# A change to a kernel

A Trainium2 kernel in raw Bass. Each change is traced through the code before it is run; then its result is given, and at the end why.

## The inputs

From the reference program:

~~~python
D_MODEL = 1024
BATCH = 1
SEQ = 256
DEPTH = 2
N_MIXERS = 2
N_CONV_LAYERS = (DEPTH + 1) // 2
N_ATTN_LAYERS = DEPTH // 2
D_FF = 2816
CONV_WIDTH = 3
HEAD_DIM = 64
N_HEADS = D_MODEL // HEAD_DIM
DILATION_GROUPS = ((128, 1), (512, 4), (2048, 16))
N_GROUPS = len(DILATION_GROUPS)
BLOCK = 128
N_BUCKETS = 32
MAX_EXACT = N_BUCKETS // 2
MAX_DISTANCE = 2048
RMS_EPS = 1e-6
NEG_INF = -1e30
DEPTH_2 = 1
RET_HEADS = 4
RET_DK = 128
RET_DV = D_MODEL // RET_HEADS
GDN_HEADS = 4
GDN_DK = 128
GDN_DV = D_MODEL // GDN_HEADS
CHUNK = 64
CONV_K = 4
N_GROUPS_2 = 4
EXPERTS_PER_GROUP = 4
TOP_K = 2
D_FF_EXPERT = 512
ROPE_BASE = 10000.0
NORM_EPS = 1e-6
L2_EPS = 1e-6
N_MOD = 6
RET_QK = RET_HEADS * RET_DK
RET_V = RET_HEADS * RET_DV
GDN_QK = GDN_HEADS * GDN_DK
GDN_V = GDN_HEADS * GDN_DV
IN_WIDTHS = (RET_QK, RET_QK, RET_V, RET_V, GDN_QK, GDN_QK, GDN_V, GDN_V, GDN_HEADS, GDN_HEADS, D_MODEL, D_MODEL)
D_IN = sum(IN_WIDTHS)
F32 = jnp.float32
_drawn_inputs = setup_inputs
def setup_inputs(seed=0):
    out = dict(first_inputs(seed))
    for name, value in second_inputs(seed + 1).items():
        if name != "x":
            out[name + "_2"] = value
    return out
def setup_inputs(seed=0):
    import zlib
    import numpy as np
    out = dict(_drawn_inputs(seed))
    spreads = {}
    factors = {'attn_q_gain': 7.848,
     'attn_k_gain': 7.566,
     'mod_b_2': 4.138,
     'norm_mix_w_2': 8.0,
     'gdn_a_log_2': 4.455,
     'gdn_dt_bias_2': 3.543,
     'gdn_norm_w_2': 8.0,
     'norm_ffn_w_2': 8.0,
     'b_group_2': 8.0,
     'b_router_2': 33.427}
    for name, (base, spread) in spreads.items():
        noise = np.random.default_rng([zlib.crc32(name.encode()), seed]).standard_normal(out[name].shape)
        drawn = base * np.exp(spread * noise) if base else spread * noise
        out[name] = jnp.asarray(drawn.astype(out[name].dtype))
    for name, factor in factors.items():
        out[name] = (out[name] * factor).astype(out[name].dtype)
    return out
~~~

## The kernel

This version passes the check below. Parts that the changes do not touch are left out, as marked.

~~~python
from contextlib import ExitStack
import numpy as np
import concourse.bass as bass
from concourse import mybir
F32 = mybir.dt.float32
F32R = mybir.dt.float32r
U32 = mybir.dt.uint32
ALU = mybir.AluOpType
ACT = mybir.ActivationFunctionType
AX_X = mybir.AxisListType.X
P = 128
T = 256
TT = T // P
D = 1024
KT = D // P
# ... lines 16 to 22 left out
HEADS, DH = 16, 64
ATT_G = 3
DILATION = ((128, 1), (512, 4), (2048, 16))
BUCKETS = 32
RH, DK, DV = 4, 128, 256
# ... lines 28 to 32 left out
RAW = 6
SPLIT = 4
# ... lines 35 to 37 left out
U0 = {}
# ... lines 39 to 42 left out
    U0[_name] = _at
    _at += _n
COL = {}
_at = 0
for _name, _n in (("ffn1", 16), ("mix", 16), ("ffn2", 16), ("conv", 24), ("nmix2", 8), ("nffn2", 8), ("c", 8),
                  ("qgain", 3), ("kgain", 3)):
    COL[_name] = _at
    _at += _n
ROWS_A = _at
for _name, _n in (("modb", 48), ("taps", 64)):
    COL[_name] = _at
# ... lines 54 to 59 left out
          ("gz0", GZ), ("gz1", GZ + 512), ("gb0", GATE_B), ("gb1", GATE_B + 512),
          ("rg0", RG), ("rg1", RG + 512), ("ga0", GATE_A), ("ga1", GATE_A + 512))
# ... lines 62 to 68 stand in the diff
        ORDER = {
            "start_pool": (("eps_set", 1), ("ones_set", 1), ("zero_set", 1), ("gd_pad", 2), ("gx_zeroed", 2), ("back_ready", 2)),
# ... lines 71 to 78 left out
                           ("gd_off1", 2), ("gd_u_copy1", 2), ("ret_dec0", 4), ("ret_dec1", 4), ("gd_vnew", 2), ("ret_rstd0", 1),
                           ("ret_y0", 4), ("go_rstd0", 1), ("go_y0", 4), ("ret_rstd1", 1), ("ret_y1", 4), ("go_rstd1", 1), ("go_y1", 4)),
# ... lines 81 to 88 stand in the diff
            "landed_f": (("x_loaded0", 16), ("table_first", 16)),
            "landed_g": (("x_loaded1", 16), ("table_rest", 96)),
# ... lines 91 to 102 left out
        def S(name):
            name = COUNTER.get(name, name)
            if name not in sems:
                sems[name] = ctx.enter_context(nc.semaphore(name))
            return sems[name]
        def sb(name, shape, dt=F32, scope=ctx):
            return scope.enter_context(nc.sbuf_tensor(name, shape, dt))
# ... lines 110 to 118 left out
        xT_hi, xT_lo = xT[:, :, 0, :], xT[:, :, 1, :]
# ... lines 120 to 126 left out
        ps = ctx.enter_context(nc.psum_tensor("ps", [P, 8, 512], F32))
# ... lines 128 to 132 left out
        bias_vec = nc.dram_tensor("bias_by_distance", (ATT_G * HEADS, DIST), F32, kind="Internal")
# ... lines 134 to 159 left out
        with ExitStack() as sc:
            qT = sb("qT", [P, ATT_G, KT, T], F32, sc)
            kT = sb("kT", [P, ATT_G, KT, T], F32, sc)
            vt = sb("vt", [P, ATT_G, TT, D], F32, sc)
            with ExitStack() as s2:
                qnorm1 = sb("qnorm1", [P, TT, 512], F32, s2)
                hss = sb("hss", [P, TT * 8], F32, s2)
# ... lines 167 to 175 stand in the diff
                arec = sb("arec", [P, TT, HEADS], F32, s2)
        part = [w16[:, i * 1024:i * 1024 + 1024].rearrange("p (t n) -> p t n", t=TT) for i in range(4)]
        stage, sqr, qnorm = part[0:2], part[2], [part[3], qnorm1]
# ... lines 179 to 234 left out
                xtok = sb("xtok", [P, TT, D], F32, s2)
# ... lines 236 to 260 left out
            before = sb("before", [P, TT, EXPERTS], F32, sc)
# ... lines 262 to 272 left out
        ident = sb("ident", [P, P])
        ones = sb("ones", [P, P])
        mirror = sb("mirror", [P, P])
# ... lines 276 to 287 left out
        def load_unit(sp, u, halves):
            if u >= RAW:
                sp.wait_ge(S("pair_used"), u - RAW + 1)
            for dst, src in halves:
                sp.dma_start(dst, src).then_inc(S(f"raw_loaded{u % RAW}"), 16)
        def load_first_unit(sp, halves):
            for half, sem in zip(halves, ("first_loaded", "raw_loaded0")):
# ... lines 295 to 305 left out
        def round_unit(act, u):
# ... lines 307 to 311 left out
            nc.scalar.activation(hi[u % SPLIT][:, :], raw[u % RAW][:, :], ACT.Copy).then_inc(S("hi_ready"), 1)
# ... lines 313 to 319 left out
        def round_first_unit(act, half):
            act.wait_ge(S("raw_loaded0" if half else "first_loaded"), 32)
            nc.scalar.activation(hi[0][:, HALF[half]], raw[0][:, HALF[half]], ACT.Copy).then_inc(S("hi_ready" if half else "first_hi"), 1)
            done.add(("a", 0))
        def split_first_unit(dve, half):
            dve.wait_ge(S("hi_ready" if half else "first_hi"), 1 + (0 if half else AT["first_hi"]))
            nc.vector.tensor_tensor(lo[0][:, HALF[half]], raw[0][:, HALF[half]], hi[0][:, HALF[half]].bitcast(F32),
                                    ALU.subtract).then_inc(S("lo_ready" if half else "first_lo"), 1)
# ... lines 328 to 332 left out
        def warm(n, bank):
            for _ in range(n):
                nc.tensor.matmul(ps[:, bank, 0:P], ones[:, :], ones[:, :], start=True, stop=True, skip_group_check=True)
        def product(dst, w_hi, w_lo, x_hi, x_lo, start, stop):
            nc.tensor.matmul(dst, w_hi, x_hi, start=start, stop=False, skip_group_check=True)
            nc.tensor.matmul(dst, w_hi, x_lo, start=False, stop=False, skip_group_check=True)
            return nc.tensor.matmul(dst, w_lo, x_hi, start=False, stop=stop, skip_group_check=True)
        def unit_parts(u):
            return hi[u % SPLIT][:, :], lo[u % RAW][:, :]
        def out_products(u, o_hi, o_lo, k0, first, last, order):
            w_hi, w_lo = (x.rearrange("p (k n) -> p k n", k=2) for x in unit_parts(u))
            for k, t in order:
                for n in range(2):
                    ts, ns = slice(t * P, t * P + P), slice(n * 512, n * 512 + 512)
# ... lines 347 to 353 left out
        def out_pair(pe, u, parts, turn_first):
            for i, (o_hi, o_lo, k0, ready) in enumerate(parts):
                ready()
# ... lines 357 to 360 left out
            out_products(u, o_hi, o_lo, k0, False, False, [(0, 1), (1, 1)]).then_inc(S("pair_used"), 1)
            o_hi, o_lo, k0, _ = parts[1]
# ... lines 363 to 375 stand in the diff
            for t in range(TT):
                last = tok_products(u, half, banks[t], t)
            last.then_inc(S("pair_used"), 1)
        def early_units(pe, u, n, turn_second, wait_half=None, bank_free=lambda: None, turn_at=(1, 5)):
            for t in range(TT):
                for i in range(2):
# ... lines 382 to 385 left out
                    w_hi, w_lo = (x.rearrange("p (k n) -> p k n", k=KT) for x in unit_parts(u + i))
                    ts = slice(t * P, t * P + P)
# ... lines 388 to 403 left out
        def early_copy_act(act, stage, tmp, t):
            for i in range(2):
                wait_early(act, stage, t, i)
                nc.scalar.activation(tmp[:, t, i, :], ps[:, 2 * t + i, 0:T], ACT.Copy).then_inc(S("early_copy"), 1)
# ... lines 408 to 416 left out
        def feat_unit(pe, u, bank):
            pe_wait_unit(pe, u)
            w_hi, w_lo = (x.rearrange("p (k n) -> p k n", k=KT) for x in unit_parts(u))
# ... lines 420 to 425 left out
        def halves_k(u, src, nk):
            dst = raw[u % RAW][:, :].rearrange("p (k n) -> p k n", k=nk)
            return [(dst[:, 0:nk // 2, :], src[:, 0:nk // 2, :]), (dst[:, nk // 2:nk, :], src[:, nk // 2:nk, :])]
        def root_act(act):
            nc.scalar.activation(root[:, :], eps[:, :], ACT.Sqrt)
        def norm_act(act, n, t):
# ... lines 432 to 437 left out
            nc.scalar.activation(rms[:, t:t + 1], ssq[:, t:t + 1], ACT.Sqrt, bias=eps[:, 0:1], scale=1.0 / D).then_inc(S("norm_rms"), 1)
# ... lines 439 to 465 left out
        def turn_act(act, n, t, scale, shift=None):
            ts, q = slice(t * P, t * P + P), turned_together(n)
            for k in range(KT):
                if k % q == 0:
                    act.wait_ge(S("turned"), TURN_AT["turned", n] + (KT * t + k) // q + 1)
                if n in BY_VALUE:
                    nc.scalar.activation(val[:, k, ts], turn_place(n, t, k), ACT.Identity, scale=scale[:, k:k + 1],
                                         bias=shift[:, k:k + 1]).then_inc(S("turned_val"), 1)
                else:
                    nc.scalar.activation(xT_hi[:, k, ts], turn_place(n, t, k), ACT.Identity, scale=scale[:, k:k + 1],
                                         bias=0.0).then_inc(S("xT_hi_act"), 1)
        def turn_dve(dve, n, t, scale=None):
            ts = slice(t * P, t * P + P)
            if n in BY_VALUE:
                for q in range(2):
                    ks = slice(4 * q, 4 * q + 4)
                    dve.wait_ge(S("turned_val"), TURN_AT["turned_val", n] + 8 * t + 4 * q + 4)
                    nc.vector.tensor_copy(xT_hi[:, ks, ts], val[:, ks, ts]).then_inc(S("xT_hi_ready"), 1)
# ... lines 484 to 508 left out
                turn_dve(dve, n, t, scale)
        def whole_turn_pe(pe, src, ready, counts):
# ... lines 511 to 517 stand in the diff
        def whole_turn_act(act):
            for k in range(KT):
                act.wait_ge(S("turned"), TURN_AT["turned", WHOLE] + 2 * (k // 2) + 2)
                nc.scalar.activation(val[:, k, :], ps[:, k // 2, (k % 2) * T:(k % 2) * T + T], ACT.Copy).then_inc(S("turned_val"), 1)
        def whole_turn_dve(dve):
            for k in range(0, KT, 2):
                dve.wait_ge(S("turned_val"), TURN_AT["turned_val", WHOLE] + k + 2)
                nc.vector.tensor_copy(xT_hi[:, k:k + 2, :], val[:, k:k + 2, :]).then_inc(S("xT_hi_ready"), 1)
                dve.wait_ge(S("xT_hi_ready"), TURN_AT["xT_hi_ready", WHOLE] + k // 2 + 1)
                nc.vector.tensor_tensor(xT_lo[:, k:k + 2, :], val[:, k:k + 2, :], xT_hi[:, k:k + 2, :].bitcast(F32),
# ... lines 528 to 546 left out
        def ffn_sp(sp, f, w_in, w_out, mod_src=None, mod_ring=None, mod_n=0):
# ... lines 548 to 579 left out
        def ffn_act(act, f):
# ... lines 581 to 585 left out
            def first_hi():
                act.wait_ge(S("first_turned"), f.base // N_FFN + 1)
                nc.scalar.activation(m["h_hi"][0][:, :, :].rearrange("p k t -> p (k t)"), ps[:, 5, :], ACT.Copy).then_inc(S("hid_hi"), 1)
            def lo_half(j, ft):
# ... lines 590 to 592 left out
                nc.scalar.activation(m["sum"][ft][:, :, :], ps[:, GU[ft][0]:GU[ft][1] + 1, T:2 * T], ACT.Copy).then_inc(S("gu_part"), 1)
# ... lines 594 to 597 left out
            def hidden_hi(j):
# ... lines 599 to 601 left out
                nc.scalar.activation(m["h_hi"][j % 2][:, :, :].rearrange("p k t -> p (k t)"), m["prod"][j % 2][:, :],
                                     ACT.Copy).then_inc(S("hid_hi"), 1)
# ... lines 604 to 626 left out
        def ffn_dve(dve, f, mod_ring=None, mod_part=None, mod_acc=None, mod_n=0):
            m, last = f.mem, N_FFN - 1
            def modulation(it, b):
                dve.wait_ge(S(f"mod_loaded{b}"), it * 32 + (mod_n * 128 + 32))
                for k in range(4):
                    kk = 4 * b + k
# ... lines 633 to 656 left out
            def gated(j):
# ... lines 658 to 660 left out
                for ft in range(2):
                    ts = slice(ft * T, ft * T + T)
# ... lines 663 to 696 left out
        def ffn_pe(pe, f, n, turn_second, turn_first, wait_half=None, bank_free=lambda: None, last_step=lambda: None):
            m = f.mem
            def gate_up(i, ft):
# ... lines 700 to 705 left out
                w_hi, w_lo = (x.rearrange("p (k g n) -> p k g n", k=KT, g=2) for x in unit_parts(u))
# ... lines 707 to 790 left out
        def gates_act(act):
            act.wait_ge(S("gate_sum"), 1)
            for c in range(4):
                nc.scalar.activation(gate_row[:, :, c * 256:c * 256 + 256], ps[:, ACC[c], :].rearrange("p (v n) -> p v n", v=2),
                                     ACT.Copy).then_inc(S("gate_row"), 1)
# ... lines 796 to 816 left out
        def out_pe(pe, u0, o_hi, o_lo, ready, turn_first, then=lambda m: None):
# ... lines 818 to 822 left out
        CB = [(0, 1, 6), (3, 4, 5), (6, 7, 0), (1, 2, 3)]
# ... lines 824 to 844 left out
        def conv_act(act):
            def copy(i):
# ... lines 847 to 851 left out
                nc.scalar.activation(c_sb[:, :, :].rearrange("p f t -> p (f t)"), ps[:, CB[i][1], :],
                                     ACT.Copy).then_inc(S("conv_c"), 1)
# ... lines 854 to 867 left out
        def conv_dve(dve):
            nc.vector.memset(vpad[:, :, 0:2], 0.0).then_inc(S("conv_pad"), 1)
            dve.wait_ge(S("conv_pad"), 1)
            def mix(i):
                wait_used(dve, U0["conv"] + 3 * i + 2)
                dve.wait_ge(S("conv_c"), i + 1)
                bank = ps[:, CB[i][2], :].rearrange("p (f t) -> p f t", f=2)
                nc.vector.tensor_tensor(vpad[:, :, 2:T + 2], c_sb[:, :, :], bank, ALU.mult).then_inc(S("conv_v"), 1)
# ... lines 876 to 888 left out
                bank = ps[:, CB[i][0], :].rearrange("p (f t) -> p f t", f=2)
                nc.vector.tensor_tensor(yval[:, :, :], cacc[:, :, :], bank, ALU.mult).then_inc(S("conv_y"), 1)
# ... lines 891 to 903 left out
                    mix(3)
            split_ahead(dve, U0["ffn1"])
# ... lines 906 to 921 stand in the diff
            pool.dma_start(relb[:, :], a["rel_bias"]).then_inc(S("bias_in"), 16)
            pool.dma_start(bmask[:, :], a["dist_mask"]).then_inc(S("bias_in"), 16)
            pool.dma_start(mirror[:, :], a["mirror"]).then_inc(S("mirror_in"), 16)
            pool.wait_ge(S("bias_masked"), AT["bias_masked"] + 1)
            pool.dma_start(bias_vec.ap(), bvec[:, :]).then_inc(S("bias_out"), 16)
        def bias_pe(pe):
            pe.wait_ge(S("bias_in"), 48)
            pe.wait_ge(S("cols_copied"), 2)
            nc.tensor.matmul(ps[0:ATT_G * HEADS, 2, 0:DIST], relb[:, :], onehot[:, :], start=True, stop=True).then_inc(S("bias_mm"), 1)
        def bias_dve(dve):
            dve.wait_ge(S("bias_mm"), 1)
            dve.wait_ge(S("bias_in"), 48)
# ... lines 934 to 946 stand in the diff
                pe.wait_ge(S("qk_norm"), q + 1)
# ... lines 948 to 957 stand in the diff
                    wait_xT(pe, n, t, kk)
                    if (t, kk) == (0, 7):
                        turn_second()
                for t in range(TT):
# ... lines 962 to 970 stand in the diff
                if ch >= 2:
                    pe.wait_ge(S("qkv_copy"), 2 * (ch - 1))
# ... lines 973 to 1034 stand in the diff
            whole_turn_pe(pe, att_o, "att_half", (2, 2))
            warm(BRIDGE_TURN, 7)
            out_pe(pe, U0["att_out"], xT_hi, xT_lo, lambda m: wait_whole(pe, 2 * m), turn_first)
        def att_act(act, n):
            def post(ch):
                u = U0["att"] + 2 * ch
                wait_used(act, u + 1)
                g, c = ch // 6, ch % 6
                q = qk_index(ch)
                if is_qk(ch) and q >= 2:
                    act.wait_ge(S("qk_norm"), q - 1)
                for t in range(TT):
                    dst = stage[q % 2][:, t, :] if is_qk(ch) else vt[:, g, t, (c - 4) * 512:(c - 4) * 512 + 512]
                    nc.scalar.activation(dst, ps[:, 2 * (ch % 2) + t, :], ACT.Copy).then_inc(S("qkv_copy"), 1)
                if is_qk(ch):
                    act.wait_ge(S("qkv_copy"), 2 * ch + 2)
                    if q:
                        act.wait_ge(S("qk_ss"), q)
                    nc.scalar.activation(sqr[:, :, :], stage[q % 2][:, :, :], ACT.Square).then_inc(S("qk_sq"), 1)
                    act.wait_ge(S("qk_ss"), q + 1)
                    nc.scalar.activation(hrms[:, :], hss[:, :], ACT.Sqrt, bias=eps[:, 0:1], scale=1.0 / DH).then_inc(S("qk_rms"), 1)
            for ch in range(NCH):
                round_unit(act, U0["att"] + 2 * ch)
# ... lines 1058 to 1064 stand in the diff
                act.wait_ge(S("att_nmax"), s + 1)
# ... lines 1066 to 1082 stand in the diff
        def att_dve(dve, n):
            def norm(ch):
# ... lines 1085 to 1088 left out
                nc.vector.tensor_reduce(hss[:, :], sqr[:, :, :].rearrange("p t (h d) -> p (t h) d", d=DH), AX_X,
# ... lines 1090 to 1093 left out
                if q >= 2:
                    dve.wait_ge(S("qk_turned"), q - 1)
                nc.vector.tensor_tensor(qnorm[q % 2][:, :, :].rearrange("p t (h d) -> p (t h) d", d=DH),
                                        stage[q % 2][:, :, :].rearrange("p t (h d) -> p (t h) d", d=DH),
                                        hrstd[:, :].rearrange("p (h o) -> p h o", o=1).to_broadcast([P, TT * 8, DH]),
                                        ALU.mult).then_inc(S("qk_norm"), 1)
# ... lines 1100 to 1107 stand in the diff
                                            cols[:, gain:gain + 1], None, ALU.mult).then_inc(S("qk_evac"), 1)
            for ch in range(NCH):
                split_unit(dve, U0["att"] + 2 * ch)
                split_unit(dve, U0["att"] + 2 * ch + 1)
                if ch >= 3 and is_qk(ch - 3):
# ... lines 1113 to 1129 stand in the diff
            def half_out(hf):
# ... lines 1131 to 1137 stand in the diff
                    ins = nc.vector.tensor_tensor(att_o[:, t, hf * 512:hf * 512 + 512].rearrange("p (h d) -> p h d", d=DH),
                                                  ps[:, 6 + t, :].rearrange("p (h d) -> p h d", d=DH),
# ... lines 1140 to 1145 stand in the diff
                    split_ahead(dve, U0["att_out"], (AHEAD.index(s - 1),))
                if s + 2 < 2 * HEADS:
                    logits(s + 2)
                if s % 2:
# ... lines 1150 to 1156 stand in the diff
            whole_turn_dve(dve)
            out_dve(dve, U0["att_out"])
# ... lines 1159 to 1214 left out
        def chunk_half(pe, j, pair):
            c, half, u = j // 2, j % 2, mix_u(j)
            if pair == 0:
                pe_wait_unit(pe, u)
            w_hi = hi[u % SPLIT][:, :].rearrange("p (k n) -> p k n", k=4)
            w_lo = lo[u % RAW][:, :].rearrange("p (k n) -> p k n", k=4)
            for t in range(TT):
                if c and half == pair == 0:
                    pe.wait_ge(S("proj_copy"), 2 * (c - 1) + t + 1)
                ts = slice(t * P, t * P + P)
                for k in range(2 * pair, 2 * pair + 2):
                    kk = 4 * half + k
# ... lines 1227 to 1289 left out
        def mix_out_pe(pe, turn_first):
            def ready(m):
                pe.wait_ge(S("mo_lo"), m + 1)
                if m == 0:
                    pe.wait_ge(S("go_y1"), AT["go_y1"] + 4)
# ... lines 1295 to 1348 left out
        def gdn_scores_pe(pe):
            pe.wait_ge(S("gd_qkT"), AT["gd_qkT"] + 4)
            for t in range(TT):
                ts = slice(t * P, t * P + P)
                heads(lambda hd, c: nc.tensor.matmul(ps[:, 4 + t, c], gT[:, 1, hd, ts], gT[:, 1, hd, ts], start=True, stop=True,
                                                     skip_group_check=True)).then_inc(S("gd_kk"), 1)
            for t in range(TT):
                ts = slice(t * P, t * P + P)
                heads(lambda hd, c: nc.tensor.matmul(ps[:, 6 + t, c], gT[:, 0, hd, ts], gT[:, 1, hd, ts], start=True, stop=True,
                                                     skip_group_check=True)).then_inc(S("gd_qk"), 1)
        def gdn_at_pe(pe):
            for t in range(TT):
                pe.wait_ge(S("gd_a"), AT["gd_a"] + 4 * t + 4)
                heads(lambda hd, c: nc.tensor.transpose(ps[:, 4 + t, c], amat[:, t, hd, :], ident[:, :])).then_inc(S("gd_at"), 1)
        def gdn_qk_t_pe(pe):
            pe.wait_ge(S("gd_vtok1"), AT["gd_vtok1"] + 2)
            for t in range(TT):
                pe.wait_ge(S("gd_qkd"), t + 1)
                heads(lambda hd, c: nc.tensor.transpose(ps[:, 2 + t, c], dec[:, t, hd, :], ident[:, :])).then_inc(S("gd_qk_t"), 1)
# ... lines 1368 to 1477 left out
        def mix_proj_act(act):
# ... lines 1479 to 1519 left out
            def post(c):
                kind = CHUNKS[c][0]
                half = int(kind[2]) if len(kind) == 3 else 0
                hs = slice(half * 512, half * 512 + 512)
                gated = {"gb0": 0, "gb1": 1, "rg0": 2, "rg1": 3, "ga0": 4, "ga1": 5}.get(kind)
                if c == 0:
                    act.wait_ge(S("gd_turned"), AT["gd_turned"] + 2)
                for t in range(TT):
                    if t == 0:
                        act.wait_ge(S("proj_t0"), c + 1)
                    else:
                        wait_used(act, mix_u(2 * c + 1))
                    if gated and t == 0:
                        act.wait_ge(S("sig_used"), gated)
                    if gated == 0 and t == 0:
                        act.wait_ge(S("rope_done"), 4)
                    dst = {"rq": rqk[:, 0, t, :], "rk": rqk[:, 1, t, :], "rv": rv[:, t, hs], "rg": sig[:, t, :],
                           "gz": gg[:, t, hs], "ga": sig[:, t, :], "gb": sig[:, t, :]}[kind[:2]]
                    func = {"rg": ACT.Silu, "gz": ACT.Silu, "ga": ACT.Sigmoid, "gb": ACT.Sigmoid}.get(kind[:2], ACT.Copy)
                    nc.scalar.activation(dst, ps[:, t, :], func).then_inc(S("proj_copy"), 1)
# ... lines 1540 to 1965 left out
        H = P // 2
# ... lines 1967 to 2374 left out
            then(nc.vector.scalar_tensor_tensor(R("rest", 4), R("pr", 4), -2.0, R("se", 4), ALU.mult, ALU.add))
# ... lines 2376 to 2379 left out
            then(nc.vector.tensor_tensor(choice[:, :, :], R2("pr", 4), R2("oh2", 4), ALU.add))
# ... lines 2381 to 2511 left out
        def x_of(b, k):
            j, second = HOME[b]
            x, w = x_buffer(j)[:, k, :], WIDTH[b]
            at = second * 2 * H
# ... lines 2516 to 2529 left out
        def router_pe(pe, n, t):
            if t == 0:
                pe.wait_ge(S("rw_lo"), AT["rw_lo"] + 1)
            ts = slice(t * P, t * P + P)
# ... lines 2534 to 2549 left out
        def moe_pe(pe, n0, turn_second):
# ... lines 2551 to 2569 left out
            def gate_up_unit(n, i):
                u = GUU[n][i]
                pe_wait_unit(pe, u)
                w_hi, w_lo = (x.rearrange("p (k g f) -> p k g f", k=2, g=2) for x in unit_parts(u))
# ... lines 2574 to 2576 left out
                for x, b in enumerate(blocks):
                    if i == 0:
                        wait_banks(pe, "g", b)
                    for k in range(2):
                        kk = 2 * i + k
# ... lines 2582 to 2595 left out
            def turn(b):
                pe.wait_ge(S("e_prod"), b + 1)
                if b:
                    pe.wait_ge(S("e_lo"), b)
                w = WIDTH[b]
                for k in range(4):
                    ins = nc.tensor.transpose(ps[:, 6, k * w:k * w + w], prod[b % 2][0:w, k * P:k * P + P], ident[0:w, 0:w])
                ins.then_inc(S("e_turned"), 1)
            def down_unit(n, i):
                u = DNU[n][i]
                pe_wait_unit(pe, u)
                w_hi, w_lo = (x.rearrange("p (k n) -> p k n", k=2) for x in unit_parts(u))
# ... lines 2608 to 2629 left out
            def dense_up(i, b):
                u = GUU[0][i]
                pe_wait_unit(pe, u)
                w_hi, w_lo = (x.rearrange("p (k g f) -> p k g f", k=2, g=2) for x in unit_parts(u))
                for k in range(2):
                    ss, kk = slice(b * P, b * P + P), 2 * i + k
# ... lines 2636 to 2642 left out
            def dense_down(i, t):
                u = DNU[0][i]
                pe_wait_unit(pe, u)
                w_hi, w_lo = (x.rearrange("p (k n) -> p k n", k=2) for x in unit_parts(u))
# ... lines 2647 to 2749 left out
        def gain(name, layer=0):
# ... lines 2751 to 2753 left out
        def _(act):
# ... lines 2755 to 2764 left out
            nc.scalar.activation(cs[:, :], cols[:, COL["c"]:COL["c"] + KT], ACT.Silu).then_inc(S("cs_ready"), 1)
# ... lines 2766 to 2794 left out
        def _(dve):
# ... lines 2796 to 2801 left out
            nc.vector.tensor_scalar(g, g, DH ** -0.5, None, ALU.mult).then_inc(S("cols_ready"), 2)
# ... lines 2803 to 2837 left out
        def _(pe):
# ... lines 2839 to 2841 left out
            nc.tensor.transpose(ps[:, 2, 0:ROWS_A], rows_a[0:ROWS_A, :], ident[0:ROWS_A, 0:ROWS_A]).then_inc(S("tables_turned"), 1)
            nc.tensor.transpose(ps[:, 3, 0:ROWS_B], rows_b[0:ROWS_B, :], ident[0:ROWS_B, 0:ROWS_B]).then_inc(S("tables_turned"), 1)
            def turn(n, t):
                return lambda: turn_pe(pe, n, t)
# ... lines 2846 to 2852 left out
            ffn_pe(pe, F0, 0, turn(0, 1), turn(1, 0), first_half, lambda: pe.wait_ge(S("bias_masked"), AT["bias_masked"] + 1), lambda: mod_cols_pe(pe, 0))
            pe.wait_ge(S("bias_out"), 16)
            pe.wait_ge(S("rows_zeroed"), 80)
            conv_pe(pe, 1, turn(1, 1), turn(2, 0))
            ffn_pe(pe, F1, 2, turn(2, 1), turn(3, 0), last_step=lambda: mod_cols_pe(pe, 1))
            ffn_pe(pe, F2, 3, turn(3, 1), turn(4, 0))
            att_pe(pe, 4, turn(4, 1), turn(6, 0))
            ffn_pe(pe, F3, 6, turn(6, 1), turn(7, 0))
            mix_proj_pe(pe, 7, turn(7, 1))
            mix_out_pe(pe, turn(8, 0))
# ... lines 2863 to 2869 stand in the diff
    for x, d in enumerate(dist):
        if not 0 <= d:
            continue
        b = d if d < exact else min(BUCKETS - 1, exact + int(np.log(d / exact) / np.log(2048 / exact) * (BUCKETS - exact)))
        onehot[b, x] = 1.0
        for g, (window, dil) in enumerate(DILATION):
            if d % dil == 0 and d <= window:
                mask[g * HEADS:(g + 1) * HEADS, x] = 0.0
    half = DK // 2
    inv_freq = (f(1.0) / (f(10000.0) ** (np.arange(half, dtype=f) / f(half)))).astype(f)
    ang = np.arange(T, dtype=f)[:, None] * inv_freq[None, :]
    cossin = np.stack([np.cos(ang), np.sin(ang)]).astype(f).reshape(2, TT, P, half).transpose(2, 0, 1, 3)
# ... lines 2882 to 2898 left out
    out = {
        "onehot": onehot, "dist_mask": mask, "identity": np.eye(P), "mirror": np.eye(P)[::-1], "cossin": cossin, "ret_decay": decay.transpose(1, 0, 2),
        "tri": i <= j, "incl": i >= j, "lev1": lev[0], "levT": np.stack([m.T for m in lev], 1),
        "iota4": np.tile(np.arange(4) + 16, (P, 1)), "strict": i < j, "slot_no": np.tile(np.arange(T), (P, 1)), "moe_cols": moe_cols,
# ... lines 2903 to 2932 left out
~~~

## The check

Each version is built for the chip and then run in the instruction-level simulator with its race detector on. The run must end, and the outputs must be finite and agree with the reference within bounds. A version can fail by a data race, a semaphore race, a deadlock, NaN or inf, wrong values, a read of memory that it has not written, or a refusal by the build. The simulator fills memory that was never written with NaN and refuses most reads of bytes that still belong to an earlier tile. The race detector takes semaphore waits and drains, with what follows from them, as order. Queue order serves between TensorE's matmuls and transposes, except in the row-tile case below; on another engine it does not order a compute instruction's write after an earlier compute instruction's read, whatever the distance. It also counts as data races, when nothing orders them, two engines on one PSUM bank and 32-partition quadrant, reads included; two matmuls from different row tiles of one tiling mode into one bank and quadrant; and two Pool instructions in which different Q7 cores both read or both write the same 16 partitions, the cores being counted from each operand's start partition. A wait on an engine's compute instruction covers its earlier compute instructions. Most reads of SBUF or PSUM bytes last written under another tensor's name are refused, padding included.

## Change 1, to the kernel above

~~~diff
--- before.py
+++ after.py
@@ -62,7 +62,8 @@
 MOD_PAIR = {0: (0, 1), 1: (3, 4), 3: (2, 5)}
 BRIDGE_START, BRIDGE_TURN, BRIDGE_ATT = 12, 6, 12
 LEVELS = 7
-DIST = 384
+DIST = 512
+ODD, EVEN = 0, 256
 def build(nc, a, out):
     with ExitStack() as ctx:
         sems = {}
@@ -81,8 +82,8 @@
             "mix_tensor": (("gab_T", 1), ("gab_mm", 1), ("gd_turned", 2), ("gd_gc", 1), ("gd_gb", 2), ("gd_qk_turned", 1), ("gd_vt0", 1), ("gd_kk", 2), ("gd_qk", 2),
                            ("gd_vt1", 1), ("gd_at", 2), ("ret_turned", 2), ("gd_w", 1), ("ret_score0", 2), ("gd_u", 2), ("ret_score1", 2),
                            ("gd_s", 1), ("gd_out0", 1), ("ret_out0", 1), ("gd_ws", 1), ("gd_out1", 1), ("ret_out1", 1)),
-            "landed_a": (("bias_tile0", 128), ("gathered0", 64)),
-            "landed_b": (("bias_tile1", 128), ("gathered1", 64)),
+            "landed_a": (("bias_tile0", 256), ("gathered0", 64)),
+            "landed_b": (("bias_tile1", 256), ("gathered1", 64)),
             "landed_c": (("wab_in", 16), ("gathered2", 64)),
             "landed_d": (("mirror_in", 16), ("gathered3", 48)),
             "landed_e": (("bias_in", 48), ("table_put", 64)),
@@ -167,9 +168,10 @@
                 hrms = sb("hrms", [P, TT * 8], F32, s2)
                 hrstd = sb("hrstd", [P, TT * 8], F32, s2)
             with ExitStack() as s2:
-                bt = [sb(f"bt{i}", [P, ATT_G, T], F32, s2) for i in range(2)]
-                prob = [[sb(f"prob{t}{i}", [P, ATT_G * P * (t + 1)], F32, s2) for i in range(2)] for t in range(TT)]
-                probT = [sb("probT0", [P, ATT_G * P], F32, s2), sb("probT1", [P, ATT_G * T], F32, s2)]
+                probT = [sb(f"probT{t}", [P, 4 * P], F32, s2) for t in range(TT)]
+                sb("probT_end", [P, 64], F32, s2)
+                bt = [sb(f"bt{i}", [P, 5, P], F32, s2) for i in range(2)]
+                prob = [[sb(f"prob{t}{i}", [P, 4 * P], F32, s2) for i in range(2)] for t in range(TT)]
                 amax = sb("amax", [P, 2 * TT], F32, s2)
                 namax = sb("namax", [P, 2 * TT], F32, s2)
                 asum = sb("asum", [P, TT, HEADS], F32, s2)
@@ -363,13 +365,14 @@
             out_products(u + 1, o_hi, o_lo, k0, False, True, [(0, 1)])
             turn_first()
             out_products(u + 1, o_hi, o_lo, k0, False, True, [(1, 1)]).then_inc(S("pair_used"), 1)
-        def tok_products(u, half, bank, t, ready=lambda k: None):
+        def every_second(x, k, t):
+            return x[:, k, :].rearrange("p (i t) -> p t i", t=TT)[:, t, :]
+        def tok_products(u, half, bank, t, ready=lambda k: None, pick=every_second):
             w_hi, w_lo = (x.rearrange("p (k n) -> p k n", k=4) for x in unit_parts(u))
-            ts = slice(t * P, t * P + P)
             for k in range(4):
                 kk = 4 * half + k
                 ready(kk)
-                last = product(ps[:, bank, :], xT_hi[:, kk, ts], xT_lo[:, kk, ts], w_hi[:, k, :], w_lo[:, k, :], kk == 0, kk == KT - 1)
+                last = product(ps[:, bank, :], pick(xT_hi, kk, t), pick(xT_lo, kk, t), w_hi[:, k, :], w_lo[:, k, :], kk == 0, kk == KT - 1)
             return last
         def tok_unit(pe, u, half, banks):
             pe_wait_unit(pe, u)
@@ -511,7 +514,7 @@
             for t in range(TT):
                 pe.wait_ge(S(ready), counts[t])
                 for k in range(KT):
-                    ins = nc.tensor.transpose(ps[:, k // 2, (k % 2) * T + t * P:(k % 2) * T + t * P + P],
+                    ins = nc.tensor.transpose(ps[:, k // 2, (k % 2) * T:(k % 2) * T + T].rearrange("p (i t) -> p t i", t=TT)[:, t, :],
                                               src[:, t, k * P:k * P + P], ident[:, :])
                     if t == TT - 1:
                         ins.then_inc(S("turned"), 1)
@@ -906,16 +909,23 @@
         NCH = 6 * ATT_G
         def is_qk(ch):
             return ch % 6 < 4
-        LOG0, SUM_AT = 2, ATT_G * P
+        SUM_BANK = 1
+        CHUNK_OF = (2, 3, 0, 1, 4, 5)
+        def log_bank(s):
+            return 0 if s % 2 else 2 if s else 4
+        def key_blocks(t):
+            same = [(g, t) for g in range(ATT_G)]
+            return [(0, 0)] + same if t else same + [(0, 1)]
         AHEAD = (10, 20)
         def qk_index(ch):
             return 4 * (ch // 6) + min(ch % 6, 4)
         def att_sp(sp):
             src = a["attn_w_qkv"].rearrange("o (k p) n -> p (o k) n", p=P)
             for ch in range(NCH):
+                at = (6 * (ch // 6) + CHUNK_OF[ch % 6]) * 512
                 for half in range(2):
                     u = U0["att"] + 2 * ch + half
-                    load_unit(sp, u, halves_k(u, src[:, 4 * half:4 * half + 4, ch * 512:ch * 512 + 512], 4))
+                    load_unit(sp, u, halves_k(u, src[:, 4 * half:4 * half + 4, at:at + 512], 4))
             out_sp(sp, U0["att_out"], a["attn_w_out"].rearrange("o k n -> (o k) n"))
         def bias_pool(pool):
             pool.dma_start(onehot[:, :], a["onehot"]).then_inc(S("bias_in"), 16)
@@ -934,13 +944,13 @@
             nc.vector.tensor_tensor(bvec[:, :], ps[0:ATT_G * HEADS, 2, 0:DIST], bmask[:, :], ALU.add).then_inc(S("bias_masked"), 1)
         def att_pool(pool):
             pool.wait_ge(S("bias_out"), 16)
-            pool.wait_ge(S("qk_turned"), 12)
-            pool.wait_ge(S("qk_evac"), 24)
             for hd in range(HEADS):
                 if hd >= 2:
                     pool.wait_ge(S("att_logit"), 2 * (hd - 1))
-                src = bass.AP(bias_vec, hd * DIST, [[1, P], [HEADS * DIST, ATT_G], [1, T]])
-                pool.dma_start(bt[hd % 2][:, :, :], src).then_inc(S(f"bias_tile{hd % 2}"), 16)
+                same = bass.AP(bias_vec, hd * DIST + EVEN, [[1, P], [HEADS * DIST, ATT_G], [1, P]])
+                other = bass.AP(bias_vec, hd * DIST + ODD, [[1, P], [1, TT], [1, P]])
+                pool.dma_start(bt[hd % 2][:, 1:4, :], same).then_inc(S(f"bias_tile{hd % 2}"), 16)
+                pool.dma_start(bt[hd % 2][:, 0:5:4, :], other).then_inc(S(f"bias_tile{hd % 2}"), 16)
         def att_pe(pe, n, turn_second, turn_first):
             def turn(ch):
                 q = qk_index(ch)
@@ -948,10 +958,11 @@
                 if q >= 2:
                     pe.wait_ge(S("qk_evac"), 2 * (q - 1))
                 for pr in range(4):
+                    dst = ps[:, 4 + 2 * (q % 2) + pr // 2, (pr % 2) * T:(pr % 2) * T + T]
                     for t in range(TT):
-                        last = nc.tensor.transpose(ps[:, 4 + 2 * (q % 2) + pr // 2, (pr % 2) * T + t * P:(pr % 2) * T + t * P + P],
-                                                   qnorm[q % 2][:, t, pr * P:pr * P + P],
-                                                   mirror[:, :] if ch % 6 < 2 else ident[:, :])
+                        half = dst.rearrange("p (e t i) -> p t i e", e=2, t=TT)[:, t, :, :] if ch == 0 else dst[:, t * P:t * P + P]
+                        last = nc.tensor.transpose(half, qnorm[q % 2][:, t, pr * P:pr * P + P],
+                                                   ident[:, :] if ch % 6 < 2 else mirror[:, :])
                 last.then_inc(S("qk_turned"), 1)
             def first_chunk():
                 def ready(t, kk):
@@ -962,9 +973,53 @@
                     for half in range(2):
                         if t == 0:
                             pe_wait_unit(pe, U0["att"] + half)
-                        last = tok_products(U0["att"] + half, half, t, t, lambda kk: ready(t, kk))
+                        last = tok_products(U0["att"] + half, half, t, t, lambda kk: ready(t, kk), lambda x, k, t: x[:, k, t * P:t * P + P])
                         if t:
                             last.then_inc(S("pair_used"), 1)
+            PT, O = {0: 5, 1: 3}, {0: 6, 1: 7}
+            def scores(s):
+                hd, t = s // 2, s % 2
+                r, pr = (hd % 2) * DH, hd // 2
+                if s >= 2:
+                    pe.wait_ge(S("att_logit"), s - 1)
+                for c, (g, b) in enumerate(key_blocks(t)):
+                    last = nc.tensor.matmul(ps[:, log_bank(s), c * P:c * P + P], qT[r:r + DH, g, pr, t * P:t * P + P],
+                                            kT[r:r + DH, g, pr, b * P:b * P + P], start=True, stop=True, skip_group_check=True)
+                last.then_inc(S("att_score"), 1)
+            def turn_probs(s):
+                t = s % 2
+                pe.wait_ge(S("att_exp"), s + 1)
+                if s >= 2:
+                    pe.wait_ge(S(f"att_probT{t}"), s // 2)
+                for c in range(4):
+                    last = nc.tensor.transpose(ps[:, PT[t], c * P:c * P + P], prob[t][s // 2 % 2][:, c * P:c * P + P], mirror[:, :])
+                last.then_inc(S("att_turned"), 1)
+            def values(s):
+                hd, t = s // 2, s % 2
+                pe.wait_ge(S(f"att_probT{t}"), hd + 1)
+                if hd == 8 and t == 0:
+                    pe.wait_ge(S("att_half"), 1)
+                for c, (g, b) in enumerate(key_blocks(t)):
+                    last = nc.tensor.matmul(ps[:, O[t], (hd % 8) * DH:(hd % 8) * DH + DH], probT[t][:, c * P:c * P + P],
+                                            vt[:, g, b, hd * DH:hd * DH + DH], start=c == 0, stop=c == 3, skip_group_check=True)
+                last.then_inc(S("att_value"), 1)
+            def sums(hf):
+                pe.wait_ge(S("att_exp"), HEADS if hf == 0 else 2 * HEADS)
+                if hf:
+                    pe.wait_ge(S("att_rec"), 1)
+                for t in range(TT):
+                    last = nc.tensor.matmul(ps[:, SUM_BANK, t * 8:t * 8 + 8], mirror[:, :], asum[:, t, hf * 8:hf * 8 + 8],
+                                            start=True, stop=True, skip_group_check=True)
+                last.then_inc(S("att_sums"), 1)
+            def rest():
+                for s in range(2 * HEADS):
+                    if s + 2 < 2 * HEADS:
+                        scores(s + 2)
+                    if s:
+                        turn_probs(s)
+                        values(s - 1)
+                    if s == HEADS:
+                        sums(0)
             pe.wait_ge(S("mirror_in"), 16)
             first_chunk()
             for ch in range(NCH):
@@ -973,62 +1028,18 @@
                 for half in range(2):
                     if ch:
                         tok_unit(pe, U0["att"] + 2 * ch + half, half, (2 * (ch % 2), 2 * (ch % 2) + 1))
-                if ch >= 2 and is_qk(ch - 2):
+                    if ch == NCH - 1 and half == 0:
+                        turn(ch - 2)
+                        pe.wait_ge(S("qkv_copy"), 2 * NCH - 2)
+                        pe.wait_ge(S("qk_evac"), 22)
+                        scores(0)
+                        scores(1)
+                if 2 <= ch < NCH - 1 and is_qk(ch - 2):
                     turn(ch - 2)
+            pe.wait_ge(S("qk_evac"), 24)
+            turn_probs(0)
             pe.wait_ge(S("qkv_copy"), 2 * NCH)
-            warm(BRIDGE_ATT, 0)
-            pe.wait_ge(S("qk_evac"), 24)
-            LOG, PT, O = {0: LOG0, 1: 0}, {0: 5, 1: 3}, {0: 6, 1: 7}
-            def scores(s):
-                hd, t = s // 2, s % 2
-                r, pr, w = (hd % 2) * DH, hd // 2, P * (t + 1)
-                if s >= 2:
-                    pe.wait_ge(S("att_logit"), s - 1)
-                if s == HEADS + 4:
-                    pe.wait_ge(S("att_rec"), 1)
-                for g in range(ATT_G):
-                    c = g * w
-                    last = nc.tensor.matmul(ps[:, LOG[t] + c // 512, c % 512:c % 512 + w], qT[r:r + DH, g, pr, t * P:t * P + P],
-                                            kT[r:r + DH, g, pr, 0:w], start=True, stop=True, skip_group_check=True)
-                last.then_inc(S("att_score"), 1)
-            def turn_probs(s):
-                t = s % 2
-                pe.wait_ge(S("att_exp"), s + 1)
-                if s >= 2:
-                    pe.wait_ge(S(f"att_probT{t}"), s // 2)
-                for c in range(ATT_G * (t + 1)):
-                    last = nc.tensor.transpose(ps[:, PT[t] + c // 4, (c % 4) * P:(c % 4) * P + P], prob[t][s // 2 % 2][:, c * P:c * P + P], mirror[:, :])
-                last.then_inc(S("att_turned"), 1)
-            def values(s):
-                hd, t = s // 2, s % 2
-                pe.wait_ge(S(f"att_probT{t}"), hd + 1)
-                if hd == 8 and t == 0:
-                    pe.wait_ge(S("att_half"), 1)
-                nb = t + 1
-                for g in range(ATT_G):
-                    for b in range(nb):
-                        c = g * nb + b
-                        last = nc.tensor.matmul(ps[:, O[t], (hd % 8) * DH:(hd % 8) * DH + DH], probT[t][:, c * P:c * P + P],
-                                                vt[:, g, b, hd * DH:hd * DH + DH], start=(c == 0), stop=(c == ATT_G * nb - 1),
-                                                skip_group_check=True)
-                last.then_inc(S("att_value"), 1)
-            def sums(hf):
-                pe.wait_ge(S("att_logit"), HEADS + 3 if hf == 0 else 2 * HEADS)
-                for t in range(TT):
-                    last = nc.tensor.matmul(ps[:, LOG0, SUM_AT + t * 8:SUM_AT + t * 8 + 8], mirror[:, :], asum[:, t, hf * 8:hf * 8 + 8],
-                                            start=True, stop=True, skip_group_check=True)
-                last.then_inc(S("att_sums"), 1)
-            scores(0)
-            scores(1)
-            warm(BRIDGE_ATT, 7)
-            for s in range(2 * HEADS):
-                if s + 2 < 2 * HEADS:
-                    scores(s + 2)
-                turn_probs(s)
-                if s:
-                    values(s - 1)
-                if s == HEADS:
-                    sums(0)
+            rest()
             values(2 * HEADS - 1)
             sums(1)
             warm(BRIDGE_TURN, 3)
@@ -1058,7 +1069,6 @@
                 round_unit(act, U0["att"] + 2 * ch + 1)
                 if ch:
                     post(ch - 1)
-            post(NCH - 1)
             def exp(s):
                 hd, t = s // 2, s % 2
                 x = prob[t][hd % 2][:, :]
@@ -1066,17 +1076,19 @@
                 nc.scalar.activation(x, x, ACT.Exp, bias=namax[:, s % 4:s % 4 + 1],
                                      accum_out=asum[:, t, hd:hd + 1]).then_inc(S("att_exp"), 1)
             exp(0)
+            exp(1)
+            post(NCH - 1)
             for s in range(2 * HEADS):
                 if s in AHEAD:
                     round_ahead(act, U0["att_out"], (AHEAD.index(s),))
                 hd, t = s // 2, s % 2
-                if s + 1 < 2 * HEADS:
+                if 1 <= s and s + 1 < 2 * HEADS:
                     exp(s + 1)
                 if t == 0:
                     act.wait_ge(S("att_turned"), s + 1)
                     if hd:
                         act.wait_ge(S("att_value"), s - 1)
-                    nc.scalar.activation(probT[0][:, :], ps[:, 5, 0:ATT_G * P], ACT.Copy).then_inc(S("att_probT0"), 1)
+                    nc.scalar.activation(probT[0][:, :], ps[:, 5, :], ACT.Copy).then_inc(S("att_probT0"), 1)
             whole_turn_act(act)
             out_act(act, U0["att_out"])
             round_ahead(act, U0["ffn3"])
@@ -1100,8 +1112,8 @@
             def evac(ch):
                 g, c, q = ch // 6, ch % 6, qk_index(ch)
                 dve.wait_ge(S("qk_turned"), q + 1)
-                dst = qT if c < 2 else kT
-                gain = COL["qgain" if c < 2 else "kgain"] + g
+                dst = kT if c < 2 else qT
+                gain = COL["kgain" if c < 2 else "qgain"] + g
                 for half in range(2):
                     k0 = 4 * (c % 2) + 2 * half
                     nc.vector.tensor_scalar(dst[:, g, k0:k0 + 2, :].rearrange("p k t -> p (k t)"), ps[:, 4 + 2 * (q % 2) + half, :],
@@ -1113,17 +1125,14 @@
                     evac(ch - 3)
                 if ch >= 1 and is_qk(ch - 1):
                     norm(ch - 1)
-            evac(NCH - 3)
             def logits(s):
                 hd, t = s // 2, s % 2
-                w = P * (t + 1)
                 dve.wait_ge(S("att_score"), s + 1)
-                dve.wait_ge(S(f"bias_tile{hd % 2}"), 16 * (hd // 2 + 1))
+                dve.wait_ge(S(f"bias_tile{hd % 2}"), 32 * (hd // 2 + 1))
                 if s >= 4:
                     dve.wait_ge(S("att_turned"), s - 3)
-                src = ps[:, 0:2, :].rearrange("p b n -> p (b n)")[:, 0:ATT_G * T] if t else ps[:, 2, 0:ATT_G * P]
-                nc.vector.tensor_tensor_reduce(prob[t][hd % 2][:, :].rearrange("p (g w) -> p g w", g=ATT_G),
-                                               src.rearrange("p (g w) -> p g w", g=ATT_G), bt[hd % 2][:, :, T - w:T],
+                bias = bt[hd % 2][:, :, :].rearrange("p b j -> p (b j)")[:, (1 - t) * P:(5 - t) * P]
+                nc.vector.tensor_tensor_reduce(prob[t][hd % 2][:, :], ps[:, log_bank(s), :], bias,
                                                1.0, -3.0e38, ALU.add, ALU.max, amax[:, s % 4:s % 4 + 1]).then_inc(S("att_logit"), 1)
                 dve.wait_ge(S("att_logit"), s + 1)
                 nc.vector.tensor_scalar(namax[:, s % 4:s % 4 + 1], amax[:, s % 4:s % 4 + 1], -1.0, None, ALU.mult).then_inc(S("att_nmax"), 1)
@@ -1131,7 +1140,7 @@
                 dve.wait_ge(S("att_value"), 16 * (hf + 1))
                 hs = slice(8 * hf, 8 * hf + 8)
                 dve.wait_ge(S("att_sums"), hf + 1)
-                bank = ps[:, LOG0, SUM_AT:SUM_AT + TT * 8].rearrange("p (t h) -> p t h", t=TT)
+                bank = ps[:, SUM_BANK, 0:TT * 8].rearrange("p (t h) -> p t h", t=TT)
                 nc.vector.reciprocal(arec[:, :, hs], bank).then_inc(S("att_rec"), 1)
                 dve.wait_ge(S("att_rec"), hf + 1)
                 for t in range(TT):
@@ -1140,6 +1149,7 @@
                                                   arec[:, t, hs].rearrange("p (h o) -> p h o", o=1).to_broadcast([P, 8, DH]), ALU.mult)
                 ins.then_inc(S("att_half"), 1)
             logits(0)
+            evac(NCH - 3)
             logits(1)
             for s in range(2 * HEADS):
                 if s - 1 in AHEAD:
@@ -1150,7 +1160,7 @@
                     dve.wait_ge(S("att_turned"), s + 1)
                     if s >= 3:
                         dve.wait_ge(S("att_value"), s - 1)
-                    nc.vector.tensor_copy(probT[1][:, :], ps[:, 3:5, :].rearrange("p b n -> p (b n)")[:, 0:ATT_G * T]).then_inc(S("att_probT1"), 1)
+                    nc.vector.tensor_copy(probT[1][:, :], ps[:, 3, :]).then_inc(S("att_probT1"), 1)
                 if s == HEADS:
                     half_out(0)
             half_out(1)
@@ -2863,7 +2873,7 @@
             moe_pe(pe, 8, turn(8, 1))
 def constants():
     f = np.float32
-    dist = 255 - np.arange(DIST)
+    dist = np.concatenate([255 - 2 * np.arange(256), 254 - 2 * np.arange(256)])
     onehot = np.zeros((BUCKETS, DIST), f)
     mask = np.full((ATT_G * HEADS, DIST), NEG, f)
     exact = BUCKETS // 2
~~~

### Trace

1. Hunks in order.
- `DIST` goes from 384 to 512, with `ODD, EVEN = 0, 256`.
- `bias_tile0/1` budgets go from 128 to 256.
- The second attention scope is reordered: `probT`, a 64-float `probT_end`, `bt` of 5 blocks, `prob` of 4 blocks.
- `tok_products` picks every second token by default.
- `whole_turn_pe` writes stepped columns.
- `log_bank`, `key_blocks` and `CHUNK_OF` are new. Weight columns load in K, Q, V order.
- `att_pool` loses two waits and issues two DMAs per head.
- `turn` swaps ident and mirror and scatters for `ch == 0`.
- Scores start inside the last chunk; sums move to bank 1.
- ACT, DVE and `dist` follow.

2. Bias indices. Q rows are mirrored, so row p is query index i = 127-p of parity t. Key j has parity b, so the distance is 254 - 2(p+j) + (t-b).
- Same parity gives 254-2x, the `EVEN` table.
- t=1, b=0 gives 255-2x, `ODD` at offset 0. t=0, b=1 gives 253-2x, `ODD` at offset 1.
- `other` has middle dim `[1, TT]` onto `0:5:4`, so block 0 gets offset 0 and block 4 gets offset 1.
- `logits` takes blocks 0..3 for t=1 and 1..4 for t=0, matching `key_blocks`.
- The largest x is 1+127+127 = 255 in `ODD` and 254 in `EVEN`: in range.
- Dilations 4 and 16 admit even distances only, so the dropped cross-parity blocks of groups 1 and 2 were fully masked.

3. Token order. Does `ch == 0`, computed with contiguous halves, agree with the rest? Token t*128+2i+e must land at e*128+t*64+i. The `"p (e t i) -> p t i e"` view walks (i, e) for fixed t and gives exactly that. Chunk 0 is K group 0 under `CHUNK_OF`, uses ident, and `evac` sends c<2 to `kT` with `kgain`. Chunks 2 and 3 use mirror and go to `qT` with `qgain`. V chunks use `every_second`, so `vt[:, g, b]` is indexed by parity. `whole_turn_pe` puts index i of parity t at column 2i+t, restoring natural order. These transposes are fp32, so the pairwise-write trap of the Trainium skill page "PSUM — Partial Sum Buffer" (1- or 2-byte transposes) does not apply; stepped fp32 columns land at their own addresses.

4. Aliasing after the removed pool waits. `pool.wait_ge(S("qk_turned"), 12)` and the `qk_evac` wait kept `bt` off `qnorm1`. The first scope is 4096 B for `qnorm1` plus `hss`, `hrms`, `hrstd` at 64 B each: 4288 B. The new scope opens with two 2048 B `probT` and 256 B of `probT_end`: 4352 B. So `bt` and `prob` start past everything in the first scope, and early writes miss it. `probT0` overlays half of `qnorm1`, but its first write waits `att_turned >= 1`, and `turn_probs(0)` follows `turn(15)` on PE. `probT1` comes later still.

5. May early `bt` writes hit a previous phase's tensors? Pool now waits only `bias_out`. `bt` lies after `qT`, `kT`, `vt` (3 x 24576 = 73728 B) plus 4352 B, about 78 KB into the scope. Sizes of the earlier scopes and the pool body are left out; no printed line puts another tensor there.

6. Scope size: before, 6144 + 9216 + 4608 = 19968 B; after, 4352 + 5120 + 8192 = 17664 B. `bvec` and its peers grow by 512 B each; the total cannot be formed.

7. Bias semaphore. Per head there are two increments of 16; `logits` waits `32 * (hd // 2 + 1)`. Eight heads per slot give 256, the new budget. Head 2 is issued after `att_logit >= 2`, by when both of head 0's transfers were awaited, so no later increment can fill an earlier wait.

8. Last chunk on PE. At ch=17 half 0 writes banks 2,3 after `qkv_copy >= 32`. `turn(15)` has q=11, banks 6,7, with `qk_evac >= 20` covering q=9. Then `qkv_copy >= 34` frees banks 0,1, and `qk_evac >= 22` frees banks 4,5. `scores(0)` goes to bank 4, `scores(1)` to bank 0. Head 0 needs k-block 0 of Q group 2, which is ch 14, q=10: covered by 22. `evac(15)` writes blocks 4..7, disjoint. The open accumulation in banks 2,3 is not cleared, since no other matmul enters those banks before half 1.

9. Deadlock at that point? `qkv_copy` 34 comes from ACT `post(16)`, a V chunk needing unit 33 only. `qk_evac` 22 comes from DVE `evac(14)` at ch=17, after splits whose rounding needs units up to 31 used. DVE then runs `logits(0)`, `evac(15)`, `logits(1)`, whose scores are already issued. ACT runs `exp(0)`, `exp(1)`, `post(17)`. PE does half 1, waits 24, runs `turn_probs(0)` on `att_exp >= 1`, then waits 36. No wait points backward.

10. Steady state. s=1: `scores(3)` bank 0 waits `att_logit >= 2`; `turn_probs(1)` bank 3 follows `qkv_copy` 36; `values(0)` bank 6 follows `qk_evac` 24 and `att_probT0 >= 1`. ACT copied `probT0` at s=0. s=2: `scores(4)` waits 3, `values(1)` waits `att_probT1 >= 1`, supplied by DVE s=1. s=16: DVE does `logits(18)`, then `half_out(0)` needs `att_value >= 16` and `att_sums >= 1`; PE gives `values(15)` then `sums(0)`. s=17: `values(16)` waits `att_half` 1. Last: `values(31)`, `sums(1)` with `att_exp >= 32`.

11. Row tiles. Odd heads start at partition 64, even at 0, sharing banks 0 and 2. `scores(3)` in bank 0 follows `scores(1)` from row 0, but `att_logit >= 2` means DVE already waited on that matmul. `scores(2)` enters bank 2 after the ch 17 copies. Each later pair has the same wait, so the cross-row-tile exception stays closed.

12. Reuse of buffers. `logits(4)` rewrites `prob[0][0]` and slot 0 of `namax` after `att_turned >= 1`, which implies `exp(0)` is done. Bank 1 holds sums only; the second waits `att_rec >= 1`. `asum` is complete at `att_exp` 16 and 32. `warm(BRIDGE_TURN, 3)` follows `values(31)`, which awaited the last copy out of bank 3.

13. Weighing: arithmetic, banks and waits all close on printed lines. What remains unseen is the footprint of earlier phases under `bt`, and whether the builder takes the 3-D output of the ch 0 transpose. The riskiest new access is the early `bt` DMA; the 4352 B against 4288 B layout closes its known alias. The forecast is a pass.

Verdict before the run: it passes the check (chance of passing: 79 in 100).

### Result

The version passed the check.

## Why change 1 passed

A near version failed with a data race:

~~~text
RaceCondition: Single-core race (core 0)
WRITE(xtok) without proper synchronization with prior op READ(xtok) which is PE instruction #7962, but this WRITE is only synchronized with PE instructions through #7921. The current op is SDMA packets on SWDGE queue 0 (qPoolDynamic) engines 0,1,2,3,4,5,6,7,8,9,10,11,12,13,14,15 (#66 on engine 0).
Prior Instruction I-15901 :  PE Matmult wait:S[landed_a]>=144 out=[dt.float32@ps_set+3584:[[4096, 128], [1, 128]]] in=[dt.float32@ident_set:[[128, 128], [1, 128]], dt.float32@xtok_set:[[2048, 128], [1, 128]]] start_tensor_calc=True stop_tensor_calc=True is_transpose=True tile_size=(128, 128) tile_position=(0, 0) 
[cut]
~~~

From that version to this one:

~~~diff
--- before.py
+++ after.py
@@ -83,6 +83,6 @@
                            ("gd_vt1", 1), ("gd_at", 2), ("ret_turned", 2), ("gd_w", 1), ("ret_score0", 2), ("gd_u", 2), ("ret_score1", 2),
                            ("gd_s", 1), ("gd_out0", 1), ("ret_out0", 1), ("gd_ws", 1), ("gd_out1", 1), ("ret_out1", 1)),
-            "landed_a": (("bias_tile0", 128), ("gathered0", 64)),
-            "landed_b": (("bias_tile1", 128), ("gathered1", 64)),
+            "landed_a": (("bias_tile0", 256), ("gathered0", 64)),
+            "landed_b": (("bias_tile1", 256), ("gathered1", 64)),
             "landed_c": (("wab_in", 16), ("gathered2", 64)),
             "landed_d": (("mirror_in", 16), ("gathered3", 48)),
~~~

The easiest place to break is a counter used later. `S` maps names through `COUNTER`, and `ORDER` puts `bias_tile0` and `gathered0` on one semaphore, `landed_a`. Each head now issues two DMAs of 16 on its tile, so eight heads per slot add 2 x 16 x 8 = 256. The line that holds is `"landed_a": (("bias_tile0", 256), ("gathered0", 64))`, with its twin for `landed_b`: a wait for the first gather's 16 must ask for 256 + 16 = 272.

The near version kept 128 in both lines. Its message shows a PE transpose of `xtok` with `wait:S[landed_a]>=144`, which is 128 + 16. The bias tiles alone bring the semaphore to 256, so the wait was already met and ordered nothing. A later write of `xtok` by SWDGE queue 0, likely the gather, then races with that read. The gather code and the computation of `AT` are left out, but 144 fits the printed budget exactly.

The deciding rule, from the code and the message, is that a wait on a shared counter must start above everything earlier users add. The Trainium skill page on DMA supports it: a semaphore counts completions, not which transfer made them.

On a chip the near version could transpose rows that have not landed (not run).

The trace in hindsight. The forecast was right. Step 7 decided it: two increments of 16 for eight heads per slot recount to 256, "the new budget". It did not say what the budget protects, namely the base of `gathered0` on the same counter, so the main risk was closed by number and not by consequence. Step 5 rested on left-out scopes and pool code, and step 6 formed no total. The result settles, for the simulator and build only, the early `bt` writes, the space and the stepped output of the `ch == 0` transpose.

To carry over. When a change alters how many DMAs increment a semaphore that later phases share, recount the total for every use and check that the declared base of the next user moved with it, on each such counter.
